# A change to a kernel

A Trainium2 kernel in raw Bass. Each change is traced through the code before it is run; then its result is given, and at the end why.

## The inputs

From the reference program:

~~~python
D_MODEL = 1024
BATCH = 1
SEQ = 128
DEPTH = 1
DEC_BATCH = 1
DEC_SEQ = 512
PAST_LEN = 128
GRID_W = 64
HR = 4
DK_R = 128
DV_R = 128
RET_CHUNK = 64
HG = 4
DK_G = 64
DV_G = 128
GATE_RANK = 16
GLA_TAU = 16.0
GLA_CHUNK = 16
MIX_W = HR * DV_R + HG * DV_G
IN_SIZES = (HR * DK_R, HR * DK_R, HR * DV_R, HR * DV_R,
            HG * DK_G, HG * DK_G, HG * DV_G, HG * DV_G,
            GATE_RANK, GATE_RANK)
IN_COLS = sum(IN_SIZES)
N_GROUPS = 4
EXPERTS_PER_GROUP = 8
N_EXPERTS = N_GROUPS * EXPERTS_PER_GROUP
TOP_K_INNER = 2
D_EXPERT = 256
ROPE_BASE = 10000.0
EPS = 1e-6
kernel_name = 'hybrid_retention_gla_hmoe_diffusion_step'
~~~

The reference program's inputs, by name, type and shape:

~~~text
x_prompt: float32 [1, 128, 1024]
x_sample: float32 [1, 512, 1024]
state_ret_fwd: float32 [1, 1, 4, 128, 128]
state_ret_bwd: float32 [1, 1, 4, 128, 128]
state_gla_fwd: float32 [1, 1, 4, 64, 128]
state_gla_bwd: float32 [1, 1, 4, 64, 128]
c: float32 [1, 1024]
c_ctx: float32 [1024]
w_ada: float32 [1, 1024, 6144]
b_ada: float32 [1, 6144]
norm1_w: float32 [1, 1024]
w_in: float32 [1, 1024, 3616]
ret_decay_fwd: float32 [1, 4]
ret_decay_bwd: float32 [1, 4]
ret_norm_w: float32 [1, 512]
gla_gate_w_fwd: float32 [1, 16, 256]
gla_gate_b_fwd: float32 [1, 256]
gla_gate_w_bwd: float32 [1, 16, 256]
gla_gate_b_bwd: float32 [1, 256]
gla_norm_w: float32 [1, 512]
w_out: float32 [1, 1024, 1024]
norm2_w: float32 [1, 1024]
router_group_w: float32 [1, 1024, 4]
router_group_b: float32 [1, 4]
router_expert_w: float32 [1, 1024, 32]
router_expert_b: float32 [1, 32]
expert_w_gate: float32 [1, 32, 1024, 256]
expert_w_up: float32 [1, 32, 1024, 256]
expert_w_down: float32 [1, 32, 256, 1024]
final_norm_w: float32 [1024]
~~~

## The kernel

This version passes the check below. Parts that the changes do not touch are left out, as marked.

~~~python
from contextlib import ExitStack
import concourse.bass as bass
from concourse import mybir
P = 128
D = 1024
KC = D // P
N_LAT = 512
N_CTX = 128
T = N_LAT + N_CTX
TILES = T // P
CTX = TILES - 1
LT = N_LAT // P
HEADS = 4
GLA_DK = 64
GRID_W = 64
RANK = 16
NE = 32
NG = 4
EPG = NE // NG
DE = 256
FC = DE // P
SLOTS = 64
MAX_OVER = 19
BLOCKS = NE + MAX_OVER
NOWHERE = 65536
EPS = 1e-6
ITEM = 256
UNIT = KC * ITEM
RING = 4
STRIP = N_LAT + N_LAT - P
LEVELS = [64, 32, 16, 8, 4, 2, 1]
LEV_TILES = [(0, 2), (2, 4), (4, 5)]
IN_COLS = 3616
POOL_TILES = 1
IN_ITEMS = [("gq", 2048, 256), ("gk", 2304, 256), ("glr", 3584, 32),
# ... lines 36 to 38 left out
CARRY_AFTER = 12
LEVEL_AFTER = 4
C_IDENT, C_ROT, C_COS, C_SIN, C_MASK = 0, 128, 256, 768, 1280
C_ONES = C_MASK + 7 * P
C_TRI = C_ONES + P
C_IOTA = C_TRI + P
C_TOK = C_IOTA + 64 + 9
C_GAT = C_TOK + TILES
C_SCA = C_GAT + 2 * TILES
C_OUT = C_SCA + 2 * TILES
C_POS = C_OUT + 1
C_ONE = C_POS + 2
C_END = C_ONE + 1
R_RELF, R_RELB, R_TF, R_TB = 0, STRIP, 2 * STRIP, 2 * STRIP + N_LAT
R_END = 2 * STRIP + 2 * N_LAT
# ... lines 54 to 56 left out
ALU = mybir.AluOpType
ACT = mybir.ActivationFunctionType
AX = mybir.AxisListType.X
class Steps:
    def __init__(self, sem, order):
        self.sem, self.order, self.n = sem, list(order), 0
    def done(self, ins, key):
        assert self.order[self.n] == key, (self.order[self.n], key)
        self.n += 1
        ins.then_inc(self.sem, 1)
    def wait(self, eng, key):
        eng.wait_ge(self.sem, self.order.index(key) + 1)
def rots_after(i, c):
    seq = [(i, c) for i in range(3, 7) for c in range(2)] + [(7, 0)]
    return seq[seq.index((i, c)) - 1] if (i, c) in seq[1:] else None
def rest_after(i):
    return [0, 1] if i == 0 else [i + 1]
def sums_after(i):
    return {0: [], 2: [], 3: [2], 4: [3], 5: [4, 5]}.get(i, rest_after(i - 1))
SUMS_READ = {5: 0, 8: 1, 12: 2}
def plan_loads():
    loads = [("ada", m, i) for m in range(2) for i in range(4)]
    for i in range(len(IN_ITEMS)):
        loads += [("in", i)] + [("rest", r) for r in rest_after(i)]
    return loads + [("out", n) for n in range(D // ITEM)]
def plan_banks():
    jobs = [("mr", n) for n in range(4)] + [("xT", 0), ("xT", 1), ("mT",)]
    jobs += [("xT", k) for k in range(2, KC)] + [("xTc", 0), ("xTc", 1)]
    for i, (name, _, w) in enumerate(IN_ITEMS):
        if name in ("gv", "rv"):
            if rots_after(i, 0) is not None:
                jobs.append(("rot", *rots_after(i, 0)))
            jobs += [("v", i, t) for t in range(TILES)]
        else:
            for c in range(max(1, w // P)):
                jobs += [("p", i, c, "lat"), ("p", i, c, "ctx")]
                if rots_after(i, c) is not None:
                    jobs.append(("rot", *rots_after(i, c)))
        if name == "glr":
            jobs += [("z", d, g, part) for d in range(2) for g in range(2) for part in ("lat", "ctx")]
        n = i - LEVEL_AFTER
        if 0 <= n <= len(LEVELS):
            jobs += [("lev", n, m, a) for m in range(len(LEV_TILES)) for a in range(2)]
        if i == CARRY_AFTER + 1:
            jobs += [("kT", d, g) for d in range(2) for g in range(2)]
            jobs += [("gu", d, n) for n in range(4) for d in range(2)]
    jobs += [job for job, _ in plan_outputs()]
    for t in range(TILES):
        jobs += [("mix", t, n) for n in range(4)]
        if t >= 1:
            jobs += [("hT", t - 1, 0), ("hT", t - 1, 1), ("lg", t - 1)]
    jobs += [("hT", CTX, 0), ("hT", CTX, 1), ("lg", CTX)]
    jobs += [("pos",), ("idx",), ("sidx",)]
    return jobs
def plan_outputs():
    order = [("o", "g", "ctx"), ("rs", "ctx"), ("rkT",), ("o", "g", 0), ("rs", 0, 0), ("rs", 0, 1), ("T", "g", "ctx"),
             ("o", "g", 1), ("rs", 0, 2), ("rs", 0, 3), ("T", "g", 0),
             ("o", "g", 2), ("rst", 0), ("rst", 1), ("T", "g", 1),
             ("o", "g", 3), ("T", "g", 2), ("o", "r", "ctx")] + [("rs", 1, s) for s in range(LT)]
    order += [("T", "g", 3), ("o", "r", 0)]
    for h in range(1, HEADS):
        order += [("rs", h + 1, s) for s in range(LT) if h + 1 < HEADS] + [("T", "r", "ctx" if h == 1 else h - 2), ("o", "r", h)]
    order += [("T", "r", 2), ("T", "r", 3)]
    return [(job, job[1:] if job[0] in "oT" else None) for job in order]
BLOCKS_OUT = [block for job, block in plan_outputs() if job[0] == "o"]
def build(nc, inp, outs):
    (x_prompt, x_sample, srf, srb, sgf, sgb, c_in, c_ctx, w_ada, b_ada, norm1_w, w_in, rdf, rdb,
     ret_norm_w, ggwf, ggbf, ggwb, ggbb, gla_norm_w, w_out, norm2_w, rgw, rgb, rew, reb,
     ewg, ewu, ewd, final_w, consts, rconsts) = inp
    y_prompt, y_sample, new_rf, new_rb, new_gf, new_gb = outs
    JOBS, LOADS = plan_banks(), plan_loads()
    NB1 = 7
    job_at = {j: n for n, j in enumerate(JOBS)}
    assert len(job_at) == len(JOBS)
    with ExitStack() as ctx:
        def sb(name, shape, dt=F32):
            return ctx.enter_context(nc.sbuf_tensor(name, shape, dt))
        def sem(name):
            return ctx.enter_context(nc.semaphore(name))
        mod_raw = nc.dram_tensor("mod_sums", (2, 4 * D), F32).ap()
        mod_dram = nc.dram_tensor("mod_rows", (2, 6 * D), F32).ap()
        hn_dram = nc.dram_tensor("hn_rows", (T, D), F32).ap()
        ys_dram = nc.dram_tensor("pick_rows", (2 * T * 2, 512), F32).ap()
        W = sb("weights", [P, 6 * UNIT])
        X = sb("x_rows", [P, TILES, D])
        H = sb("h_cols", [P, KC * T])
        Q = sb("qkv_gates", [P, 3 * KC * T])
        G = sb("attention", [P, 5 * 4 * T])
        ident = sb("ident", [P, P])
        r_used = [0]
        def rs(*shape):
            n = 1
            for v in shape:
                n *= v
            ap = G[:, 5 * D + r_used[0]:5 * D + r_used[0] + n]
            r_used[0] += n
            return ap if len(shape) == 1 else ap.rearrange("p (a b) -> p a b", a=shape[0]) if len(shape) == 2 else \
                ap.rearrange("p (a b c) -> p a b c", a=shape[0], b=shape[1])
        onorm = [sb(f"onorm{n}", [P, 4, P]) for n in range(2)]
# ... lines 156 to 161 left out
        S = sb("small", [P, 1000])
        at = [0]
        def small(*shape):
            n = 1
            for v in shape:
                n *= v
            ap = S[:, at[0]:at[0] + n]
            at[0] += n
            if len(shape) == 2:
                ap = ap.rearrange("p (a b) -> p a b", a=shape[0])
            if len(shape) == 3:
                ap = ap.rearrange("p (a b c) -> p a b c", a=shape[0], b=shape[1])
            return ap
        ring = [W[:, u * UNIT:(u + 1) * UNIT] for u in range(RING)]
        tail = W[:, RING * UNIT:6 * UNIT]
        rot_m = tail[:, 0:P]
        cosT, sinT = tail[:, P:P + N_LAT], tail[:, P + N_LAT:P + 2 * N_LAT]
# ... lines 179 to 188 left out
        cmask = tail[:, 3072:3584].rearrange("p (h t) -> p h t", h=HEADS)
        hT = H[:, :].rearrange("p (k t) -> p k t", k=KC)
        rqk = Q[:, 0:KC * T].rearrange("p (a h t) -> p a h t", a=2, h=HEADS)
        vv = Q[:, KC * T:2 * KC * T].rearrange("p (t c) -> p t c", t=TILES)
# ... lines 193 to 259 left out
        bank = [ctx.enter_context(nc.psum_tensor(f"bank{n}", [P, 512], F32)) for n in range(8)]
# ... lines 261 to 263 left out
        def where(job):
            n = job_at[job]
            return n % NB1, n // NB1
        def bk(job):
            return bank[where(job)[0]]
        def is_filled(eng, job):
            b, turn = where(job)
            eng.wait_ge(filled[b], turn + 1)
        def is_drained(eng, job):
            b, turn = where(job)
            eng.wait_ge(drained[b], turn + 1)
        def drains(ins, job):
            ins.then_inc(drained[where(job)[0]], 1)
        landed = [sem(f"ring{n}_landed") for n in range(RING)]
        ada_used = sem("ada_used")
        mod_summed = sem("mod_summed")
# ... lines 280 to 290 left out
        NL = len(LEVELS)
        dve_order = ["ms0", "mcol", "hT"]
        act_order = ["cS"] + [("ss", t) for t in range(TILES)] + [("xn", t) for t in range(TILES)] + ["lg", "softplus"]
        pool_order = ["rs0"]
# ... lines 295 to 318 left out
        for job, block in plan_outputs():
# ... lines 320 to 362 left out
        def load_used(eng, n):
# ... lines 364 to 375 left out
            else:
                is_filled(eng, ("mix", CTX, load[1]))
        def load_ready(eng, n):
            eng.wait_ge(landed[n % RING], 16 * (n // RING + 1))
        gu_landed = [sem(f"gate_up_weights{n}_landed") for n in range(4)]
        dn_landed = [sem(f"down_weights{n}_landed") for n in range(4)]
# ... lines 382 to 385 left out
        ys_written = [sem(f"expert_rows_written{n}") for n in range(2)]
# ... lines 387 to 396 left out
        def _(sp):
            for n in range(len(LOADS)):
                src, dst = w_src(n)
                if n >= RING:
                    load_used(sp, n - RING)
                sp.dma_start(dst, src).then_inc(landed[n % RING], 16)
            def load_gate_up(e, b, s):
                sp.dma_start(exb[b][:, 0:UNIT], ewg_v[bass.ds(e * P, P), :]).then_inc(s, 16)
                sp.dma_start(exb[b][:, UNIT:2 * UNIT], ewu_v[bass.ds(e * P, P), :]).then_inc(s, 16)
            def load_down(e, b, s):
                sp.dma_start(exd[b], ewd_v[bass.ds(e, 1)].rearrange("e (j p) n -> p (e j) n", p=P)).then_inc(s, 16)
# ... lines 408 to 410 left out
            def mod_rows(m, dst):
                for cond in range(2):
                    sp.dma_start(dst[cond], mod_dram[cond:cond + 1, m * D:(m + 1) * D].partition_broadcast(P)).then_inc(s_bc, 16)
# ... lines 414 to 431 left out
            mod_rows(4, a2b)
            is_drained(sp, ("T", "r", HEADS - 1))
            for b in range(2):
                load_gate_up(b, b, gu_landed[b])
                load_down(b, b, dn_landed[b])
            load_used(sp, len(LOADS) - 1)
            sp.wait_ge(s_out, 16 * 2)
            for b in range(2, 4):
# ... lines 440 to 452 left out
            with sp.If(n_over > 0):
                with sp.Fori(0, n_over) as i:
# ... lines 455 to 457 left out
                    load_down(e, 0, ov_dn_landed)
            sp.wait_ge(ys_written[0], n_over * 16 + 16 * (NE // 2))
            sp.wait_ge(ys_written[1], 16 * (NE // 2))
            picks = ys_dram.rearrange("(r h) n -> r (h n)", h=2)
            for t in range(TILES):
# ... lines 463 to 477 left out
        def _(pool):
            chain = [0]
            def link(ins):
                chain[0] += 1
                ins.then_inc(pool_chain, 1)
                pool.wait_ge(pool_chain, chain[0])
# ... lines 484 to 503 left out
            def root(ap, key, rkey):
                dve.wait(pool, key)
                pool_done(nc.gpsimd.tensor_tensor(ap, ap, power[:, 0:ap.shape[1]], ALU.pow), rkey)
# ... lines 507 to 526 left out
            for i, (name, _, w) in enumerate(IN_ITEMS):
                if name in ("rq", "rk"):
                    for c in range(2):
                        a, h = ("rq", "rk").index(name), 2 * ((i - 3) % 2) + c
                        n = 2 * (i - 3) + c
                        is_drained(pool, ("p", i, c, "lat"))
                        pool_done(nc.gpsimd.tensor_tensor(rqk[:, a, h, 0:N_LAT], raw[n % 2], cosT, ALU.mult), ("cos", i, c))
                if 7 <= i < 7 + HEADS:
# ... lines 535 to 546 left out
                    tv = [cum[:, d].rearrange("p g (t n) -> p g t n", n=P) for d in range(2)]
                    ov = [lx[:, a].rearrange("p g (t n) -> p g t n", n=P) for a in range(2)]
                    dve.wait(pool, ("lqk", NL - 1))
                    pool_done(nc.gpsimd.tensor_tensor(ov[1], tb[0], tv[0], ALU.subtract), "subF")
                    dve.wait(pool, "qkF")
                    pool_done(nc.gpsimd.tensor_tensor(ov[0], tb[1], tv[1], ALU.subtract), "subB")
                    act.wait(pool, "expB")
                    for d, v in enumerate((sgf, sgb)):
                        pool.dma_start(gst[:, d, 0], v[0, 0].rearrange("(g a) d e -> (a d) g e", a=2)).then_inc(s_gs0, 16)
            is_filled(pool, ("gu", 1, 3))
            for d, v in enumerate((srf, srb)):
                pool.dma_start(rstate[:, d], v[0, 0].rearrange("h d e -> d h e")).then_inc(s_rs0, 16)
            def scaled_queries(h):
                act.wait(pool, ("qtab", h))
                if h >= 1:
                    is_filled(pool, ("o", "r", h - 1))
                link(nc.gpsimd.tensor_tensor(qd[0], rqk[:, 0, h, 0:N_LAT], qtab[0], ALU.mult))
                pool_done(nc.gpsimd.tensor_tensor(qd[1], rqk[:, 0, h, 0:N_LAT], qtab[1], ALU.mult), ("qd", h))
            scaled_queries(0)
            for b in BLOCKS_OUT:
                if b[0] == "r" and b[1] != "ctx" and b[1] < HEADS - 1:
                    scaled_queries(b[1] + 1)
                root(st2, ("ms", b), ("rs", b))
            for t in range(TILES):
                root(rstd[:, t:t + 1], ("ms2", t), ("rs2", t))
            def gather_block(col, b):
                nc.gpsimd.tensor_copy(idxc[b][:, :], idx[:, col]).then_inc(idxc_set, 1)
            def gather_rows(b, count):
                pool.wait_ge(idxc_set, count)
                pool.sem_inc(gathers_begun, 1)
                pool.indirect_dma_start(xg[b], None, hn_dram[:, :], bass.IndirectOffsetOnAxis(ap=idxc[b][:, :].bitcast(U32), axis=0),
                                        bounds_check=T - 1, oob_is_err=False).then_inc(xg_landed[b], 16)
            def scatter_rows(e, n, col):
                pool.wait_ge(y_ready, e + 1)
                pool.sem_inc(scatters_begun, 1)
                nc.gpsimd.tensor_copy(sidxc[n][:, :], sidx[:, col]).then_inc(sidxc_set, 1)
                pool.wait_ge(sidxc_set, e + 1)
                pool.sem_inc(scatters_begun, 1)
                pool.indirect_dma_start(ys_dram[:, :], bass.IndirectOffsetOnAxis(ap=sidxc[n][:, :].bitcast(U32), axis=0), yb[n], None,
                                        bounds_check=2 * T * 2 - 1, oob_is_err=False).then_inc(ys_written[n], 16)
            is_filled(pool, ("mix", CTX, 3))
            link(nc.gpsimd.memset(H[0:SLOTS, 0:4 * D], 0.0))
            dve.wait(pool, "idx")
            for n in range(2):
                pool.wait_ge(s_hnw[n], 16 * (3 - n))
            for b in range(4):
                gather_block(slice(b, b + 1), b)
                gather_rows(b, b + 1)
            dve.wait(pool, "sidx")
            with pool.Fori(1, NE // 4) as it:
                for b in range(4):
                    pool.wait_ge(xg_turned, 4 * it + b - 3)
                    gather_block(bass.ds(4 * it + b, 1), b)
                    gather_rows(b, 4 * it + b + 1)
                    scatter_rows(4 * it + b - 4, b % 2, bass.ds(4 * it + b - 4, 1))
            pool.wait_ge(xg_turned, NE - 3)
            gather_block(slice(NE, NE + 1), 0)
            gather_rows(0, NE + 1)
            for e in range(NE - 4, NE):
                scatter_rows(e, e % 2, slice(e, e + 1))
            dve.wait(pool, "dest")
            n_over = pool.value_load(over[0:1, 0:1], min_val=0, max_val=MAX_OVER)
            with pool.If(n_over > 0):
                with pool.Fori(0, n_over) as i:
                    pool.wait_ge(xg_turned, NE + 1 + i)
                    gather_block(bass.ds(NE + i, 1), 0)
                    gather_rows(0, NE + 2 + i)
                    scatter_rows(NE + i, 0, bass.ds(NE + i, 1))
            for t in range(TILES):
                pool.wait_ge(ms3_ready, t + 1)
                nc.gpsimd.tensor_tensor(rstd[:, t:t + 1], rstd[:, t:t + 1], power[:, 0:1], ALU.pow).then_inc(rs3_ready, 1)
                if t < POOL_TILES:
                    pool.wait_ge(yo_scaled, t + 1)
                    nc.gpsimd.tensor_tensor(yo[t], yo[t], fnb, ALU.mult).then_inc(yo_ready_pool, 1)
        @block.scalar
        def _(sc):
            chain = [0]
            def link(ins):
                chain[0] += 1
                ins.then_inc(act_chain, 1)
                sc.wait_ge(act_chain, chain[0])
# ... lines 628 to 650 left out
            for k in range(1, KC, 2):
                is_filled(sc, ("xT", k))
                drains(f(hT[:, k, 0:N_LAT], bk(("xT", k))[:, :], ACT.Identity, scale=mcol[:, 2, k:k + 1],
                         bias=mcol[:, 0, k:k + 1]), ("xT", k))
            sc.wait_ge(s_cols, 16 * 6)
            link(f(lg, lg, ACT.Exp))
            act.done(f(lg, lg, ACT.Copy, scale=-1.0), "lg")
            def query_tables(h):
                if h == 0:
                    dve.wait(sc, "qkB")
                else:
                    pool_s.wait(sc, ("qd", h - 1))
                link(f(qtab[0], tft[0], ACT.Exp, scale=lg[:, 0, h:h + 1]))
                act.done(f(qtab[1], tft[1], ACT.Exp, scale=lg[:, 1, h:h + 1]), ("qtab", h))
            def read_sums(q):
                sc.wait_ge(mod_summed, 4 * q + 4)
                if q:
                    sc.wait_ge(s_sums, 32 * q)
                act.done(f(mrow, mod_ps[:, :], ACT.Copy), ("mrow", q))
                act.wait(sc, ("mrow", q))
                for a in range(2):
                    sc.dma_start(mod_raw[a:a + 1, q * D:(q + 1) * D].rearrange("a (r c n) -> (a c) r n", c=2, n=P),
                                 mrow[64 * a:64 * a + 64:32, :].rearrange("c (r n) -> c r n", n=P)).then_inc(s_sums, 16)
            for i, (name, _, w) in enumerate(IN_ITEMS):
                if i in SUMS_READ:
                    read_sums(SUMS_READ[i])
                if name in ("gv", "rv"):
                    off = (512 if name == "gv" else 0) + ITEM * ((i - 7) % 2)
                    for t in range(TILES):
                        is_filled(sc, ("v", i, t))
                        drains(f(vv[:, t, off:off + ITEM], bk(("v", i, t))[:, 0:ITEM], ACT.Copy), ("v", i, t))
                else:
                    for c in range(max(1, w // P)):
                        n = 2 * (i - 3) + c
                        for part, lo, hi in (("lat", 0, N_LAT), ("ctx", N_LAT, T)):
# ... lines 686 to 688 left out
                            if name == "gq":
                                drains(f(gqk[:, 0, c, lo:hi], src, ACT.Copy, scale=GLA_DK ** -0.5), job)
                            elif name == "gk":
                                drains(f(gqk[:, 1, c, lo:hi], src, ACT.Copy), job)
                            elif name == "glr":
                                drains(f(glrT[:, lo:hi], src[0:2 * RANK, :], ACT.Copy), job)
                            elif name in ("rq", "rk"):
                                a, h = ("rq", "rk").index(name), 2 * ((i - 3) % 2) + c
                                s = float(P) ** -0.5 if a else 1.0
                                if part == "lat":
# ... lines 699 to 707 left out
                            else:
                                h = 2 * ((i - 11) % 2) + c + (4 if name == "gr" else 0)
                                if i == 11 and c == 0 and part == "lat":
                                    is_drained(sc, ("rot", 6, 1))
                                    dve.wait(sc, ("strip", HEADS - 1))
                                drains(f(gates[:, h, lo:hi], src, ACT.Silu), job)
# ... lines 714 to 752 left out
            for d, v in enumerate((new_gf, new_gb)):
                is_drained(sc, ("gu", d, 0))
                sc.dma_start(v[0, 0].rearrange("(g a) d e -> (a d) g e", a=2), gsout[:, d]).then_inc(s_gout, 16)
            for job, b in plan_outputs():
                if job == ("o", "g", 0):
                    read_sums(3)
                if job == ("rst", 0):
                    sc.wait_ge(s_sums, 32 * 4)
                if job[0] == "o":
# ... lines 762 to 768 left out
                    if b[0] == "r":
                        dve.wait(sc, ("cen", b))
                        src = onorm[BLOCKS_OUT.index(b) % 2][:, :, :]
                    else:
                        is_filled(sc, job)
                        if BLOCKS_OUT.index(b):
                            dve.wait(sc, ("ms", BLOCKS_OUT[BLOCKS_OUT.index(b) - 1]))
                        src = bk(job)[:, :].rearrange("p (a e) -> p a e", a=4)
                    act.done(f(sq, src, ACT.Square), ("sq", b))
                if job[0] == "rst":
                    d = job[1]
                    is_filled(sc, job)
                    drains(f(rsout[:, d], bk(job)[:, :].rearrange("p (h e) -> p h e", h=HEADS), ACT.Copy), job)
                    is_drained(sc, job)
                    sc.dma_start((new_rf, new_rb)[d][0, 0].rearrange("h d e -> d h e"), rsout[:, d]).then_inc(s_out, 16)
            for t in range(TILES):
# ... lines 785 to 798 left out
            def turned_tokens(e, n, free):
                sc.wait_ge(xg_turned, e + 1)
                if free is not None:
                    sc.wait_ge(gu_filled, free)
                f(xte[n], bank[n][:, :].rearrange("p (k s) -> p k s", k=KC), ACT.Copy).then_inc(xte_ready, 1)
            def silu(e, n, free):
                sc.wait_ge(gu_filled, e + 1)
                if free is not None:
                    sc.wait_ge(hid_ready, free)
                f(sil[n], bank[2 + n][:, 0:P], ACT.Silu).then_inc(sil_ready, 1)
            def experts(it, first=False, last=False):
                for b in range(4):
                    e = 4 * it + b
                    if not (last and b == 3):
                        silu(e + 1, (b + 1) % 2, None if first and b == 0 else e)
                        turned_tokens(e + 2, b % 2, e + 1)
# ... lines 815 to 840 left out
        def _(dv):
            chain = [0]
            def link(ins):
                chain[0] += 1
                ins.then_inc(dve_chain, 1)
                dv.wait_ge(dve_chain, chain[0])
            v = nc.vector
            def mean_square(out, total, n):
                return v.tensor_scalar(out, total, 1.0 / n, EPS, ALU.mult, ALU.add)
# ... lines 850 to 986 left out
            def pieces(b):
                return bk(("o", *b))[:, :].rearrange("p (a e) -> p a e", a=4)
            def centre(b):
                job, n = ("o", *b), BLOCKS_OUT.index(b)
                is_filled(dv, job)
                if n >= 2:
                    is_filled(dv, ("T", *BLOCKS_OUT[n - 2]))
                link(v.tensor_reduce(st1, pieces(b), AX, ALU.add))
                link(v.tensor_scalar(st1, st1, 1.0 / P, None, ALU.mult))
                dve.done(v.tensor_tensor(onorm[n % 2][:, :, :], pieces(b), st1.unsqueeze(2).to_broadcast([P, 4, P]), ALU.subtract),
                         ("cen", b))
                drains(v.memset(marks[:, n:n + 1], 0.0), job)
            def squares(b):
                act.wait(dv, ("sq", b))
                if BLOCKS_OUT.index(b):
                    dve.wait(dv, ("on", BLOCKS_OUT[BLOCKS_OUT.index(b) - 1]))
                link(v.tensor_reduce(st2, sq, AX, ALU.add))
                dve.done(mean_square(st2, st2, P), ("ms", b))
            def scaled(b):
                pool_s.wait(dv, ("rs", b))
                n = BLOCKS_OUT.index(b)
                o, roots = onorm[n % 2][:, :, :], st2.unsqueeze(2).to_broadcast([P, 4, P])
                if b[0] == "g":
                    if n >= 2:
                        is_filled(dv, ("T", *BLOCKS_OUT[n - 2]))
                    dve.done(v.tensor_tensor(o, pieces(b), roots, ALU.mult), ("on", b))
                    drains(v.memset(marks[:, n:n + 1], 0.0), ("o", *b))
                else:
                    dve.done(v.tensor_tensor(o, o, roots, ALU.mult), ("on", b))
# ... lines 1016 to 1103 left out
            def bc(ap, n):
                return ap.unsqueeze(2).to_broadcast([P, ap.shape[1], n])
            def iota(n, rows=TILES):
                return kiota[:, 0:n].unsqueeze(1).to_broadcast([P, rows, n])
            def first_max(x, n):
                m, eq, i = rs(TILES), rs(TILES, n), rs(TILES)
                link(v.tensor_reduce(m, x, AX, ALU.max))
                link(v.tensor_tensor(eq, x, bc(m, n), ALU.is_equal))
                link(v.scalar_tensor_tensor(eq, eq, -100.0, iota(n), ALU.mult, ALU.add))
                link(v.tensor_reduce(i, eq, AX, ALU.min))
                link(v.tensor_scalar(i, i, 100.0, None, ALU.add))
                link(v.tensor_tensor(eq, iota(n), bc(i, n), ALU.is_equal))
                return m, i, eq
# ... lines 1117 to 1202 left out
            def hidden(e, n, free):
                dv.wait_ge(sil_ready, e + 1)
                if free is not None:
                    dv.wait_ge(hid_turned, free)
                v.tensor_tensor(hid[n], sil[n], bank[2 + n][:, P:2 * P], ALU.mult).then_inc(hid_ready, 1)
            def hidden_columns(e, n, free):
                dv.wait_ge(hid_turned, e + 1)
                if free is not None:
                    dv.wait_ge(y_filled, free)
                v.tensor_copy(hidT[n], bank[6 + n][:, 0:P].rearrange("p (j s) -> p j s", j=FC)).then_inc(hidT_ready, 1)
            def expert_rows(e, n, written):
                dv.wait_ge(y_filled, e + 1)
                if written is not None:
                    dv.wait_ge(ys_written[n], written)
                v.tensor_copy(yb[n], bank[4 + n][:, :]).then_inc(y_ready, 1)
            def experts(it, first=False, last=False):
                for b in range(4):
                    e = 4 * it + b
                    if not (last and b == 3):
                        hidden(e + 1, (b + 1) % 2, None if first and b == 0 else e)
                    expert_rows(e, b % 2, None if first and b < 2 else 32 * it + 16 * (b // 2))
                    if not (last and b == 3):
                        hidden_columns(e + 1, (b + 1) % 2, None if first and b == 0 else e)
            for h in range(2):
                dv.wait_ge(s_hnw[h], 16 * (3 - h))
            hidden(0, 0, None)
            hidden_columns(0, 0, None)
            experts(0, first=True)
            with dv.Fori(1, NE // 4 - 1) as it:
                experts(it)
# ... lines 1233 to 1240 left out
            def mean_squares(t):
                dv.wait_ge(ss3_ready, t + 1)
                mean_square(rstd[:, t:t + 1], ss[:, t:t + 1], D).then_inc(ms3_ready, 1)
            def final_rows(t):
                dv.wait_ge(rs3_ready, t + 1)
                v.scalar_tensor_tensor(yo[t], X[:, t, :], rstd[:, t:t + 1], fnb, ALU.mult, ALU.mult).then_inc(yo_ready, 1)
# ... lines 1247 to 1259 left out
        def _(te):
            order = [0]
            def starts(job):
                assert JOBS[order[0]] == job, (JOBS[order[0]], job)
                order[0] += 1
                b, turn = where(job)
                if turn:
                    te.wait_ge(drained[b], turn)
                return bank[b]
            def fills(ins, job):
                ins.then_inc(filled[where(job)[0]], 1)
            mm, tr = nc.tensor.matmul, nc.tensor.transpose
            def keep_warm(n):
                for _ in range(n):
                    mm(mod_ps[:, :].rearrange("p (a c) -> p a c", a=4), ident[:, :], ident[:, :].unsqueeze(1).to_broadcast([P, 4, P]),
                       start=True, stop=True)
            act.wait(te, "cS")
            mr = [starts(("mr", n)) for n in range(4)]
            for m in range(2):
                for i in range(4):
                    te.wait_ge(landed[i], 16 * m + 16)
                    w = ring[i].rearrange("p (k c) -> p k c", k=2)
                    for half in range(2):
                        for kk in range(2):
                            ins = mm(mr[2 * m + half][0:2, :], cS[:, :, 2 * i + kk], w[:, kk, half * 512:(half + 1) * 512],
                                     start=(i == kk == 0), stop=(i == 3 and kk == 1))
                        if i == 3:
                            fills(ins, ("mr", 2 * m + half))
                    if i < 3:
                        ins.then_inc(ada_used, 1)
            def turn_modulations():
                for n in range(4):
                    is_drained(te, ("mr", n))
                ps = starts(("mT",))
                for m in range(2):
                    for k in range(KC):
                        o = 2 * (m * KC + k)
                        ins = tr(ps[:, o:o + 2], first_mod_rows[:, m * D + k:(m + 1) * D:KC], ident[0:2, 0:2])
                fills(ins, ("mT",))
            def other_modulations(r):
                dve.wait(te, ("acc", r))
                if r == 0:
                    pool_s.wait(te, "rs0")
                if r and r % 4 == 0:
                    act.wait(te, ("mrow", r // 4 - 1))
                for a in range(2):
                    for c in range(2):
                        j = 2 * a + c
                        ins = mm(mod_ps[32 * j:32 * j + 32, (r % 4) * P:(r % 4 + 1) * P], ones_c,
                                 macc[r % 2][:, a, c * P:(c + 1) * P], start=True, stop=True)
                ins.then_inc(mod_summed, 1)
            te.wait_ge(s_ident, 32)
            act.wait(te, ("xn", CTX))
            for k in range(KC):
                ps = starts(("xT", k))
                for t in range(LT):
                    ins = tr(ps[:, t * P:(t + 1) * P], xn[:, t, k * P:(k + 1) * P], ident[:, :])
                fills(ins, ("xT", k))
                if k == 1:
                    turn_modulations()
            for half in range(2):
                ps = starts(("xTc", half))
                for k in range(4 * half, 4 * half + 4):
                    ins = tr(ps[:, (k % 4) * P:(k % 4 + 1) * P], xn[:, CTX, k * P:(k + 1) * P], ident[:, :])
                fills(ins, ("xTc", half))
            def rotate(i, c):
                job = ("rot", i, c)
                is_drained(te, ("p", i, c, "lat"))
                if (i, c) == (3, 0):
                    te.wait_ge(s_tail, 32)
                ps = starts(job)
                fills(mm(ps[:, :], rot_m, raw[(2 * (i - 3) + c) % 2], start=True, stop=True), job)
            dve.wait(te, "hT")
            for k in range(1, KC, 2):
                is_drained(te, ("xT", k))
            for i, (name, _, w) in enumerate(IN_ITEMS):
                n = LOADS.index(("in", i))
                load_ready(te, n)
                wt = ring[n % RING][:, 0:KC * w].rearrange("p (k c) -> p k c", k=KC)
                if name in ("gv", "rv"):
                    if rots_after(i, 0) is not None:
                        rotate(*rots_after(i, 0))
                    for t in range(TILES):
                        ps = starts(("v", i, t))
                        for k in range(KC):
                            ins = mm(ps[:, 0:ITEM], hT[:, k, t * P:(t + 1) * P], wt[:, k, :], start=(k == 0), stop=(k == KC - 1))
                        fills(ins, ("v", i, t))
                else:
                    for c in range(max(1, w // P)):
                        m = min(P, w)
                        for part, lo, hi in (("lat", 0, N_LAT), ("ctx", N_LAT, T)):
                            ps = starts(("p", i, c, part))
                            for k in range(KC):
                                ins = mm(ps[0:m, 0:hi - lo], wt[:, k, c * m:(c + 1) * m], hT[:, k, lo:hi],
                                         start=(k == 0), stop=(k == KC - 1))
                            fills(ins, ("p", i, c, part))
                        if rots_after(i, c) is not None:
                            rotate(*rots_after(i, c))
                for r in sums_after(i):
                    other_modulations(r)
                if name == "glr":
                    te.wait_ge(s_gate, 32)
                    is_drained(te, ("p", i, 0, "ctx"))
                    is_drained(te, ("p", i, 0, "lat"))
                    for d in range(2):
                        for g in range(2):
                            for part, lo, hi in (("lat", 0, N_LAT), ("ctx", N_LAT, T)):
                                job = ("z", d, g, part)
                                ps = starts(job)
                                fills(mm(ps[:, 0:hi - lo], wgate[:, d, g * P:(g + 1) * P], glrT[:, lo:hi], start=True, stop=True), job)
                n = i - LEVEL_AFTER
                if 0 <= n <= NL:
                    dve.wait(te, ("lqk", n))
                    for m, (t0, t1) in enumerate(LEV_TILES):
                        halves = [starts(("lev", n, m, a)) for a in range(2)]
                        for t in range(t0, t1):
                            for g in range(2):
                                tt, o = slice(t * P, (t + 1) * P), (2 * (t - t0) + g) * P
                                for a in range(2):
                                    pp = slice(GLA_DK * a, GLA_DK * (a + 1))
                                    keys = (lqk if n < NL else gqk)[pp, 1, g, tt]
                                    ins = mm(halves[a][:, o:o + P], keys, lqk[pp, 0, g, tt], start=True, stop=True)
                                    if (t, g) == (t1 - 1, 1):
                                        fills(ins, ("lev", n, m, a))
                if i == CARRY_AFTER + 1:
                    for d in range(2):
                        dve.wait(te, ("qkF", "qkB")[d])
                        for g in range(2):
                            job = ("kT", d, g)
                            ps = starts(job)
                            for n in range(4):
                                t = CTX if n == 0 else (n - 1, LT - n)[d]
                                ins = tr(ps[:, n * P:(n + 1) * P], (lqk, lx)[d][:, 1, g, t * P:(t + 1) * P], ident[:, :])
                            fills(ins, job)
                    for n in range(4):
                        for d in range(2):
                            if n == 0:
                                is_drained(te, ("kT", d, 0))
                                is_drained(te, ("kT", d, 1))
                            job = ("gu", d, n)
                            ps = starts(job)
                            t = CTX if n == 0 else (n - 1, LT - n)[d]
                            for h in range(HEADS):
                                g, a = h // 2, h % 2
                                ins = mm(ps[GLA_DK * a:GLA_DK * (a + 1), g * P:(g + 1) * P],
                                         kTok[:, 4 * d + n, g, GLA_DK * a:GLA_DK * (a + 1)],
                                         vv[:, t, 512 + h * P:512 + (h + 1) * P], start=True, stop=True)
                            fills(ins, job)
            for job, b in plan_outputs():
                if job == ("o", "g", 0):
                    other_modulations(rest_after(len(IN_ITEMS) - 1)[-1])
                if job == ("o", "g", 0):
                    te.wait_ge(s_gs0, 32)
                    for d in range(2):
                        is_drained(te, ("gu", d, 3))
                if job[0] == "T":
                    dve.wait(te, ("on", b))
                if job in (("rst", 0), ("rst", 1)):
                    dve.wait(te, "kdec")
                if job == ("o", "r", "ctx"):
                    dve.wait(te, "cmask")
                    te.wait_ge(s_rs0, 32)
                if job[0:2] == ("o", "r") and b[1] != "ctx":
                    dve.wait(te, ("rm", b[1]))
                    pool_s.wait(te, ("qd", b[1]))
                ps = starts(job)
                if job[0] == "T":
                    for a in range(4):
                        ins = tr(ps[:, a * P:(a + 1) * P], onorm[BLOCKS_OUT.index(b) % 2][:, a, :], ident[:, :])
                elif job == ("o", "g", "ctx"):
                    for h in range(HEADS):
                        ins = mm(ps[:, h * P:(h + 1) * P], att[:, CTX, h, :], vv[:, CTX, 512 + h * P:512 + (h + 1) * P],
                                 start=True, stop=True)
                elif job[0:2] == ("o", "g"):
                    h = b[1]
                    g, pp = h // 2, slice(GLA_DK * (h % 2), GLA_DK * (h % 2 + 1))
                    for t in range(LT):
                        o, tt = ps[:, t * P:(t + 1) * P], slice(t * P, (t + 1) * P)
                        mm(o, att[:, t, h, :], vv[:, t, 512 + h * P:512 + (h + 1) * P], start=True, stop=False)
                        mm(o, lqk[pp, 0, g, tt], gst[pp, 0, t, g, :], start=False, stop=False)
                        ins = mm(o, lx[pp, 0, g, tt], gst[pp, 1, LT - 1 - t, g, :], start=False, stop=True)
                elif job == ("rs", "ctx"):
                    for h in range(HEADS):
                        ins = mm(ps[:, h * P:(h + 1) * P], rqk[:, 1, h, N_LAT:T], rqk[:, 0, h, N_LAT:T], start=True, stop=True)
                elif job == ("rkT",):
                    for h in range(HEADS):
                        ins = tr(ps[:, h * P:(h + 1) * P], rqk[:, 1, h, N_LAT:T], ident[:, :])
                elif job[0] == "rst":
                    for h in range(HEADS):
                        ins = mm(ps[:, h * P:(h + 1) * P], kdec[:, job[1], h, :], vv[:, CTX, h * P:(h + 1) * P], start=True, stop=True)
                elif job[0] == "rs":
                    _, h, s = job
                    ins = mm(ps[:, :], rqk[:, 1, h, s * P:(s + 1) * P], rqk[:, 0, h, 0:N_LAT], start=True, stop=True)
                elif job == ("o", "r", "ctx"):
                    for h in range(HEADS):
                        ins = mm(ps[:, h * P:(h + 1) * P], cmask[:, h, :], vv[:, CTX, h * P:(h + 1) * P], start=True, stop=True)
                else:
                    h = b[1]
                    for t in range(LT):
                        o, tt = ps[:, t * P:(t + 1) * P], slice(t * P, (t + 1) * P)
                        for s in range(LT):
                            mm(o, rmask[h][:, s, tt], vv[:, s, h * P:(h + 1) * P], start=(s == 0), stop=False)
                        for d in range(2):
                            ins = mm(o, qd[d][:, tt], rstate[:, d, h, :], start=False, stop=(d == 1))
                fills(ins, job)
            def router(t):
                dve.wait(te, ("hn", t))
                for half in range(2):
                    ps = starts(("hT", t, half))
                    for k in range(4 * half, 4 * half + 4):
                        ins = tr(ps[:, (k % 4) * P:(k % 4 + 1) * P], hn[t % 2][:, k * P:(k + 1) * P], ident[:, :])
                    fills(ins, ("hT", t, half))
                te.wait_ge(s_rt, 16 * 5)
                ps = starts(("lg", t))
                for half in range(2):
                    is_drained(te, ("hT", t, half))
                for k in range(KC):
                    ins = mm(ps[:, 0:36], hnT[:, k, :], rtw[:, k, :], start=(k == 0), stop=(k == KC - 1))
                fills(ins, ("lg", t))
            is_drained(te, ("T", "r", HEADS - 1))
            for t in range(TILES):
                for n in range(4):
                    ld = LOADS.index(("out", n))
                    load_ready(te, ld)
                    wt = ring[ld % RING].rearrange("p (k c) -> p k c", k=KC)
                    ps = starts(("mix", t, n))
                    for k in range(KC):
                        ins = mm(ps[:, 0:ITEM], hT[:, k, t * P:(t + 1) * P], wt[:, k, :], start=(k == 0), stop=(k == KC - 1))
                    fills(ins, ("mix", t, n))
                if t >= 1:
                    router(t - 1)
            keep_warm(3)
            router(CTX)
            keep_warm(8)
            dve.wait(te, "OO")
            ps = starts(("pos",))
            both = oo.rearrange("p t e -> p (t e)")
            mm(ps[:, 0:TILES * NE], ktri, both, start=True, stop=True)
            ins = mm(ps[:, TILES * NE:2 * TILES * NE], kones, both, start=True, stop=True)
            fills(ins, ("pos",))
            keep_warm(11)
            dve.wait(te, "onehots")
            ps = starts(("idx",))
            for n in range(2 * TILES):
                ins = mm(ps[0:SLOTS, 0:BLOCKS], oh_slot[:, n, :], oh_block[:, n, :], start=(n == 0), stop=(n == 2 * TILES - 1))
            fills(ins, ("idx",))
            dve.wait(te, "rowhots")
            ps = starts(("sidx",))
            for n in range(2 * TILES):
                for half in range(2):
                    ins = mm(ps[half * SLOTS:(half + 1) * SLOTS, 0:BLOCKS], oh_slot[:, n, :], oh_row[:, n, :],
                             start=(n == 0), stop=(n == 2 * TILES - 1))
            fills(ins, ("sidx",))
            assert order[0] == len(JOBS)
            for j in JOBS[-NB1:]:
                is_drained(te, j)
            keep_warm(4)
            def turn_tokens(e, n, b, gathered, free):
                te.wait_ge(xg_landed[b], gathered)
                if free is not None:
                    te.wait_ge(xte_ready, free)
                te.sem_inc(turns_begun, 1)
                for k in range(KC):
                    ins = tr(bank[n][:, k * SLOTS:(k + 1) * SLOTS], xg[b][:, k * P:(k + 1) * P], ident[0:SLOTS, 0:SLOTS])
                ins.then_inc(xg_turned, 1)
            def gate_up(e, n, b, free):
                te.wait_ge(xte_ready, e + 1)
                if free is not None:
                    te.wait_ge(hid_ready, free)
                for k in range(KC):
                    for j in range(FC):
                        ins = mm(bank[2 + n][j * SLOTS:(j + 1) * SLOTS, 0:2 * P], xte[n][:, k, :],
                                 exgu[b][:, :, k, j * P:(j + 1) * P], start=(k == 0), stop=(k == KC - 1))
                ins.then_inc(gu_filled, 1)
            def turn_hidden(e, n, free):
                te.wait_ge(hid_ready, e + 1)
                if free is not None:
                    te.wait_ge(hidT_ready, free)
                tr(bank[6 + n][:, 0:P], hid[n], ident[:, :]).then_inc(hid_turned, 1)
            def down(e, n, b, free):
                te.wait_ge(hidT_ready, e + 1)
                if free is not None:
                    te.wait_ge(y_ready, free)
                for j in range(FC):
                    for half in range(2):
                        ins = mm(bank[4 + n][half * SLOTS:(half + 1) * SLOTS, :], hidT[n][:, j, :],
                                 exd[b][:, j, half * 512:(half + 1) * 512], start=(j == 0), stop=(j == FC - 1))
                ins.then_inc(y_filled, 1)
            def experts(it, first=False, last=False):
                for b in range(4):
                    e = 4 * it + b
                    if not (last and b == 3):
                        te.wait_ge(gu_landed[(b + 1) % 4], 32 * it + (32 if b < 3 else 64))
                        gate_up(e + 1, (b + 1) % 2, (b + 1) % 4, None if first and b == 0 else e)
                        turn_tokens(e + 2, b % 2, (b + 2) % 4, 16 * it + (16 if b < 2 else 32), e + 1)
                    te.wait_ge(dn_landed[b], 16 * it + 16)
                    down(e, b % 2, b, None if first and b < 2 else e - 1)
                    if not (last and b == 3):
                        turn_hidden(e + 1, (b + 1) % 2, None if first and b == 0 else e)
            turn_tokens(0, 0, 0, 16, None)
            te.wait_ge(gu_landed[0], 32)
            gate_up(0, 0, 0, None)
            turn_tokens(1, 1, 1, 16, None)
            turn_hidden(0, 0, None)
            experts(0, first=True)
            with te.Fori(1, NE // 4 - 1) as it:
                experts(it)
# ... lines 1567 to 1569 left out
            with te.If(n_over > 0):
                with te.Fori(0, n_over) as i:
# ... lines 1572 to 1574 left out
                    for k in range(KC):
                        for j in range(FC):
                            ins = mm(bank[2][j * SLOTS:(j + 1) * SLOTS, 0:2 * P], xte[0][:, k, :],
                                     exgu[0][:, :, k, j * P:(j + 1) * P], start=(k == 0), stop=(k == KC - 1))
                    ins.then_inc(gu_filled, 1)
# ... lines 1580 to 1582 left out
def host_constants():
# ... lines 1584 to 1623 left out
    rc[:, R_TB:R_TB + N_LAT] = N_LAT - t
    return c, rc
_INS = ["x_prompt", "x_sample", "state_ret_fwd", "state_ret_bwd", "state_gla_fwd", "state_gla_bwd", "c", "c_ctx",
        "w_ada", "b_ada", "norm1_w", "w_in", "ret_decay_fwd", "ret_decay_bwd", "ret_norm_w", "gla_gate_w_fwd",
# ... lines 1628 to 1630 left out
_OUTS = [(1, N_CTX, D), (1, N_LAT, D), (1, 1, HEADS, P, P), (1, 1, HEADS, P, P), (1, 1, HEADS, GLA_DK, P),
         (1, 1, HEADS, GLA_DK, P)]
def kernel(**inputs):
    import numpy as np
    import concourse.bacc as bacc
    from concourse.bass_utils import run_bass_kernel_spmd
    nc = bacc.Bacc("TRN2", target_bir_lowering=False, num_devices=1)
    arrays, ins = {}, []
    given = [(name, np.ascontiguousarray(inputs[name])) for name in _INS]
    for name, a in given + list(zip(("consts", "rconsts"), host_constants())):
        arrays[f"in_{name}"] = a
        ins.append(nc.dram_tensor(f"in_{name}", a.shape, mybir.dt.from_np(a.dtype), kind="ExternalInput").ap())
    outs = [nc.dram_tensor(f"out_{i}", shape, F32, kind="ExternalOutput").ap() for i, shape in enumerate(_OUTS)]
    build(nc, ins, outs)
    r = run_bass_kernel_spmd(nc, [arrays], core_ids=[0])
    return tuple(r.results[0][f"out_{i}"] for i in range(len(_OUTS)))
~~~

## The check

Each version is built for the chip and then run in the instruction-level simulator with its race detector on. The run must end, and the outputs must be finite and agree with the reference within bounds. A version can fail by a data race, a semaphore race, a deadlock, NaN or inf, wrong values, a read of memory that it has not written, or a refusal by the build. The simulator fills memory that was never written with NaN and refuses most reads of bytes that still belong to an earlier tile.

## Change 1, to the kernel above

~~~diff
--- before.py
+++ after.py
@@ -583,7 +583,7 @@
                 pool.wait_ge(sidxc_set, e + 1)
                 pool.sem_inc(scatters_begun, 1)
                 pool.indirect_dma_start(ys_dram[:, :], bass.IndirectOffsetOnAxis(ap=sidxc[n][:, :].bitcast(U32), axis=0), yb[n], None,
-                                        bounds_check=2 * T * 2 - 1, oob_is_err=False).then_inc(ys_written[n], 16)
+                                        bounds_check=2 * T * 2 - 1, oob_is_err=False, compute_op=ALU.add).then_inc(ys_written[n], 16)
             is_filled(pool, ("mix", CTX, 3))
             link(nc.gpsimd.memset(H[0:SLOTS, 0:4 * D], 0.0))
             dve.wait(pool, "idx")
~~~

### Trace

1. The diff has one hunk, inside `scatter_rows`. The indirect DMA from `yb[n]` to `ys_dram[:, :]`, indexed by `sidxc[n]`, gains `compute_op=ALU.add`. The increment of `ys_written[n]` by 16, the bounds check `2 * T * 2 - 1` and the issuing engine stay. No semaphore, bank or shape changes.

2. Shapes and range. `ys_dram` is `(2 * T * 2, 512)` in F32, so 2560 rows of 2 KiB. `yb[n]` is filled by `v.tensor_copy(yb[n], bank[4 + n][:, :])`, which is 128 partitions by 512. Each scatter writes up to 128 rows, one per partition: `down` fills partitions `half * SLOTS:(half + 1) * SLOTS` for the two halves. Rows beyond 2559 are dropped by `oob_is_err=False`, and `NOWHERE = 65536` is well beyond that.

3. Is an accumulating DMA legal here? The transfer is issued from the Pool queue. The Trainium skill's DMA page ties per-element accumulate to the software generator on GpSimd and also discusses indirect scatter with accumulate-add, so engine and form are allowed. `yb` comes from fp32 PSUM; its declaration is in omitted lines, but the passing version already moves it into an F32 tensor. `ALU.add` is a plain add. No refusal is visible.

4. Do the semaphores still count correctly? For trips `it` = 1 to 7, `scatter_rows(4 * it + b - 4, b % 2, ...)` covers experts 0 to 27; the following loop covers 28 to 31. Each slot therefore gets 16 scatters, or 256 counts, and the overflow loop adds 16 per block to slot 0. The reader waits for `ys_written[0]` at `n_over * 16 + 16 * (NE // 2)` and for `ys_written[1]` at `16 * (NE // 2)`. Those values are untouched, so the run does not gain a hang.

5. What does the transfer now read? The same DMA page says an accumulate reads its destination and writes it later. Previously `ys_dram` was write-only until the `picks` reads, and its old contents did not matter. Now every scattered element becomes old value plus `yb`. The question is who writes `ys_dram` before expert 0's scatter.

6. The declaration is `nc.dram_tensor("pick_rows", (2 * T * 2, 512), F32).ap()`, with no `kind` and no data supplied: `kernel` fills `arrays` only from `_INS` and the two constant arrays. The printed uses of `ys_dram` are this scatter and `picks = ys_dram.rearrange("(r h) n -> r (h n)", h=2)`, which the sync engine sets up after all scatters. The nearby `nc.gpsimd.memset(H[0:SLOTS, 0:4 * D], 0.0)` clears SBUF in `H`, not this DRAM tensor. No printed line clears it, and omitted lines cannot be inspected, though the passing overwrite scatter needed no clear.

7. First trip by hand. At `it = 1, b = 0`, expert 0 waits on `y_ready >= 1`, copies `sidx` column 0, waits on `sidxc_set >= 1`, then scatters. For a valid destination row r, the old row r has never been written, which under this check holds NaN. NaN plus a finite value is NaN. Middle trip, `it = 4, b = 1`: expert 13 adds into its own rows, likewise unwritten. Last regular one, expert 31 on slot 1: the same.

8. Does some row receive two contributions, making the add meaningful? There are 2T = 1280 token picks, each with two halves, exactly 2560 rows, the tensor's size. The layout gives each pick half its own row, so an add has nothing earlier to sum with. An overflow block carries other picks, not a second part of the same one.

9. Are adjacent scatters a race? Experts 0 and 1 signal different semaphores, and nothing printed makes scatter 1 wait for scatter 0. With accumulate, an overlap in bytes would lose an update. By step 8 their valid rows are disjoint, so the actual bytes do not meet. A detector that took the whole declared `ys_dram[:, :]` as both read and written could object; that stays a lesser possibility, since the scatters' unordered whole-tensor writes were already present in the version that passes.

10. How does the value spread? The sync engine reads `picks` after both `ys_written` waits. The code that uses them is left out, but the pick rows are the expert results and feed `X`, then `final_rows` and the outputs. Every token has two picks, so NaN would reach every row of the two y outputs.

11. Weighing: the queue and counts are sound, and the row sets are disjoint. The decisive fault is the new read-modify-write on DRAM that no printed line initialises, met at the first scatter on every schedule. A report as a read of unwritten memory or as a race is possible, but the direct consequence is NaN in the picked rows. The forecast is NaN.

Verdict before the run: it produces NaN or inf (chance of passing: 8 in 100).

### Result

The version produced NaN or inf.

~~~text
NonfiniteError: pick_rows has 131072 nan elements, 100%
~~~

## Trying a fix

Steps 5 to 7 found this fault. The message's `pick_rows` is `ys_dram`, and its 131072 elements equal 128 rows of 1024, likely one `picks` read, all NaN. A repair that keeps the add can write zeros over all 2560 rows before the first scatter adds.

~~~diff
--- before.py
+++ after.py
@@ -385,4 +385,5 @@
         hid_turned, hidT_ready, y_ready = sem("hidden_turned"), sem("hidden_turned_ready"), sem("expert_rows_ready")
         ys_written = [sem(f"expert_rows_written{n}") for n in range(2)]
+        ys_cleared = sem("pick_rows_cleared")
         ov_gu_landed, ov_dn_landed = sem("overflow_gate_up_landed"), sem("overflow_down_landed")
         idxc_set, sidxc_set = sem("slot_tokens_set"), sem("slot_rows_set")
@@ -587,7 +588,11 @@
             is_filled(pool, ("mix", CTX, 3))
             link(nc.gpsimd.memset(H[0:SLOTS, 0:4 * D], 0.0))
+            ys_zero = ys_dram.rearrange("(t p r) n -> t p (r n)", t=TILES, p=SLOTS)
+            for t in range(TILES):
+                pool.dma_start(ys_zero[t], H[0:SLOTS, 0:4 * D]).then_inc(ys_cleared, 16)
             dve.wait(pool, "idx")
             for n in range(2):
                 pool.wait_ge(s_hnw[n], 16 * (3 - n))
+            pool.wait_ge(ys_cleared, 16 * TILES)
             for b in range(4):
                 gather_block(slice(b, b + 1), b)
~~~

Five transfers of 64 by 4096 zeros cover 2560 by 512 exactly. `link` finishes the memset before they read `H`, and the wait for 80 holds the gathers, which likely reuse that region, and every scatter. Each add then starts from 0. The risks are one more semaphore, left-out code that touches `H` in between, and a race report between accumulating scatters. These look smaller than the evidence for a pass. Chance of passing: 83 in 100.

The patched version passed the check.

The pass confirms that zeros written before the scatters close the fault with `compute_op=ALU.add` kept, and that the accumulating scatters bring no report in this check; the patched version was not run on a chip. The patch cures the fault. It orders more than the adds need: the wait for 80 also holds the gathers, because the transfers read their zeros from `H`, which the gathers likely reuse, a guess at left-out lines. A wait before the first `scatter_rows`, with zeros kept elsewhere, would serve too.

## Why change 1 failed

By the Trainium skill's DMA page, an accumulating DMA reads its destination and writes it later. It follows that the destination needs a known value first. Before the change, the plain scatter overwrote the uninitialised rows before any read of them.

A chip would not be safe with the change alone: the sum takes in whatever the DRAM held, so the outputs would be wrong unless those bytes happened to be zero, though not necessarily NaN (not run).

The trace in hindsight. The forecast was right. Step 6, with the arithmetic of step 7, decided it.

Step 8's row per pick half rests on left-out index code, though its 1280 × 2 = 2560 is right. Step 10's spread to the outputs rests on left-out code. The report likely came at a `picks` read, rather than at the first scatter, where the NaN arises.

Step 9's doubt about a race between scatters was not borne out: the patched version keeps them accumulating, with no wait added between them, and the race detector reported nothing. That they are safe beside each other still rests on their rows being disjoint.

To carry over. When a DMA that overwrites gains an accumulate op, look for the write that gives its destination a known value before the first transfer; a scratch DRAM tensor that was safe under plain writes is not safe as an addend until the rows that the adds reach hold the value that the sum starts from, and the write that put it there has been waited for.
